# A change to a kernel

A Trainium2 kernel in raw Bass. Each change is traced through the code before it is run; then its result is given, and at the end why.

## The inputs

From the reference program:

~~~python
D_MODEL = 1024
BATCH = 1
SEQ = 512
DEPTH = 1
D_MIX = D_MODEL
MLSTM_WIDTH = D_MIX // 2
N_MLSTM_HEADS = 4
HEAD_DIM = MLSTM_WIDTH // N_MLSTM_HEADS
POOL_WIDTH = D_MIX - MLSTM_WIDTH
POOL_WINDOWS = (2, 4, 8, 16)
N_POOL_GROUPS = len(POOL_WINDOWS)
POOL_GROUP_DIM = POOL_WIDTH // N_POOL_GROUPS
CONV_WIDTH = 4
CHUNK = 64
D_FF = 2816
EPS = 1e-6
OFF_QK = 0
OFF_V = 2 * MLSTM_WIDTH
OFF_O = 3 * MLSTM_WIDTH
OFF_G = 4 * MLSTM_WIDTH
OFF_P = OFF_G + 2 * N_MLSTM_HEADS
D_IN_PROJ = OFF_P + POOL_WIDTH
kernel_name = "hymba_mlstm_pool_macaron"
_drawn_inputs = setup_inputs
def setup_inputs(seed: int = 0) -> dict:
    key = jax.random.key(seed)
    ks = jax.random.split(key, 24)
    nrm = lambda k, shape, scale: jax.random.normal(k, shape, jnp.float32) * scale
    gain = lambda k, shape: 1.0 + 0.1 * jax.random.normal(k, shape, jnp.float32)
    col_scale = jnp.ones((D_IN_PROJ,), jnp.float32).at[OFF_G:OFF_P].set(0.1)
    w_in = nrm(ks[5], (DEPTH, D_MODEL, D_IN_PROJ), D_MODEL ** -0.5) * col_scale
    b_i = nrm(ks[6], (DEPTH, N_MLSTM_HEADS), 0.1)
    b_f = jnp.linspace(3.0, 6.0, N_MLSTM_HEADS, dtype=jnp.float32)[None, :] + nrm(ks[7], (DEPTH, N_MLSTM_HEADS), 0.1)
    return {
        "x": nrm(ks[0], (BATCH, SEQ, D_MODEL), 1.0),
        "ffn1_norm": gain(ks[1], (DEPTH, D_MODEL)),
        "ffn1_w_gate": nrm(ks[2], (DEPTH, D_MODEL, D_FF), D_MODEL ** -0.5),
        "ffn1_w_up": nrm(ks[3], (DEPTH, D_MODEL, D_FF), D_MODEL ** -0.5),
        "ffn1_w_down": nrm(ks[4], (DEPTH, D_FF, D_MODEL), D_FF ** -0.5),
        "mix_norm": gain(ks[8], (DEPTH, D_MODEL)),
        "w_in": w_in,
        "b_gates": jnp.concatenate([b_i, b_f], axis=-1),
        "conv_w": nrm(ks[9], (DEPTH, CONV_WIDTH, 2 * MLSTM_WIDTH), CONV_WIDTH ** -0.5),
        "conv_b": nrm(ks[10], (DEPTH, 2 * MLSTM_WIDTH), 0.01),
        "mh_norm": gain(ks[11], (DEPTH, MLSTM_WIDTH)),
        "pool_w": nrm(ks[12], (DEPTH, N_POOL_GROUPS, POOL_GROUP_DIM, POOL_GROUP_DIM), POOL_GROUP_DIM ** -0.5),
        "pool_scale": gain(ks[13], (DEPTH, POOL_WIDTH)),
        "w_out": nrm(ks[14], (DEPTH, D_MIX, D_MODEL), D_MIX ** -0.5),
        "ffn2_norm": gain(ks[15], (DEPTH, D_MODEL)),
        "ffn2_w_gate": nrm(ks[16], (DEPTH, D_MODEL, D_FF), D_MODEL ** -0.5),
        "ffn2_w_up": nrm(ks[17], (DEPTH, D_MODEL, D_FF), D_MODEL ** -0.5),
        "ffn2_w_down": nrm(ks[18], (DEPTH, D_FF, D_MODEL), D_FF ** -0.5),
        "final_norm": gain(ks[19], (D_MODEL,)),
    }
def setup_inputs(seed=0):
    import zlib
    import numpy as np
    out = dict(_drawn_inputs(seed))
    spreads = {}
    factors = {'conv_b': 24.57}
    for name, (base, spread) in spreads.items():
        noise = np.random.default_rng([zlib.crc32(name.encode()), seed]).standard_normal(out[name].shape)
        drawn = base * np.exp(spread * noise) if base else spread * noise
        out[name] = __import__('jax').numpy.asarray(drawn.astype(out[name].dtype))
    for name, factor in factors.items():
        out[name] = (out[name] * factor).astype(out[name].dtype)
    return out
~~~

## The kernel

This version passes the check below. Parts that the changes do not touch are left out, as marked.

~~~python
from contextlib import ExitStack
import numpy as np
import concourse.bass as bass
from concourse import mybir
F32 = mybir.dt.float32
F32R = mybir.dt.float32r
I32 = mybir.dt.int32
ALU = mybir.AluOpType
ACT = mybir.ActivationFunctionType
P = 128
T = 512
D = 1024
# ... lines 13 to 15 left out
HEADS = 4
TB = T // P
# ... lines 18 to 38 left out
WO_UNIT = PL_UNIT + HEADS
# ... lines 40 to 46 left out
HALF = T // 2
KH = KD // 2
# ... lines 49 to 53 left out
SUMW = 64
# ... lines 55 to 63 left out
V_MEAN_D = V_BG + 1
# ... lines 65 to 67 left out
S_OFF = {0: 0, 1: 512, 3: 896, 2: 1024}
S_COLS = 1280
def build_layer(nc, weights, pool_w, x_t, vecs, consts, out):
    ctx = ExitStack()
    with ctx:
# ... lines 73 to 85 left out
        QK, VB, SC, PO, PW, NM, SEL = 0, 8, 12, 15, 17, 18, 19
# ... lines 87 to 90 left out
        ones = sb("ones", [P, P])
        mask = sb("mask", [P, P])
        rcol = sb("rcol", [P, TB])
        ycol = sb("ycol", [P, TB])
        tcol = sb("tcol", [P, TB])
        bcol = sb("bcol", [P, TB])
        acol = sb("acol", [P, TB])
        qcol = sb("qcol", [P, TB])
        dcol = sb("dcol", [P, TB])
        cols = sb("cols", [P, 2 * TB * HEADS])
        emcol = sb("emcol", [P, TB * HEADS])
        em2 = sb("em2", [P, TB * HEADS])
# ... lines 103 to 107 left out
        arena = sb("arena", [P, 6, T])
        key_sum = sb("key_sum", [P, T])
        ps = ctx.enter_context(nc.psum_tensor("ps", [P, 8, T], F32))
        ccol, mcol = cols[:, 0:TB * HEADS], cols[:, TB * HEADS:]
# ... lines 112 to 126 left out
        probs = arena[:, 0:3].rearrange("p a n -> p (a n)")[:, 0:S_COLS]
        r_diag, t1, sqn = arena[:, 3], arena[:, 4], arena[:, 5]
        r_all = (work[:, 4], work[:, 3])
        gate_of = (work[:, 0], work[:, 1])
        pool_u = (work[:, 2], work[:, 0])
        pool_sums = ((work[:, 3], work[:, 4]), (arena[:, 0], arena[:, 1]))
# ... lines 133 to 137 left out
        ps_num, ps_col, ps_rep = ps[:, 5], ps[:, 6], ps[:, 7]
# ... lines 139 to 168 left out
        g_dve, g_act, cm_made, cols_made = sem("g_dve"), sem("g_act"), sem("cm_made"), sem("cols_made")
        v_hi_made, v_made = sem("v_hi_made"), sem("v_made")
        o_scaled, o_made = sem("o_scaled"), sem("o_made")
        r_rep, r_copied, r_diag_made, e_made = sem("r_rep"), sem("r_copied"), sem("r_diag_made"), sem("e_made")
        sc_made, p_made, p_hi_made, p_split = sem("sc_made"), sem("p_made"), sem("p_hi_made"), sem("p_split")
        ks_step, ks_made = sem("ks_step"), sem("ks_made")
        num_made, sqn_made, t1_made, ms_h = sem("num_made"), sem("sqn_made"), sem("t1_made"), sem("ms_h")
        hcol_step, h_rep, hm_made = sem("hcol_step"), sem("h_rep"), sem("hm_made")
        mix_hi_made, mix_made = sem("mix_hi_made"), sem("mix_made")
        pu_made, win_step, pool_step, pool_done = sem("pu_made"), sem("win_step"), sem("pool_step"), sem("pool_done")
# ... lines 179 to 192 left out
        def factor(i, par, p):
            h = PLACE[i] + (par if i == 4 else 0)
            s = (AFTER[p] + h // 2) % SLOTS
            at = slice((h % 2) * T, (h % 2 + 1) * T)
# ... lines 197 to 204 left out
        def _(sp):
# ... lines 206 to 214 left out
            def load_block(p, s, j):
                n = SUP[p] + 2 * s + j // 2
                at = slice((j % 2) * T, (j % 2 + 1) * T)
# ... lines 218 to 256 left out
            for a in range(2):
                at = slice(a * HALF, (a + 1) * HALF)
# ... lines 259 to 269 left out
        def _(pe):
# ... lines 271 to 277 left out
            def column_block(n, seen, acc, before=None, m_hi=xg_hi, m_lo=xg_lo, plain=False, halves=False):
# ... lines 279 to 282 left out
                for k in range(KD):
# ... lines 284 to 288 left out
                    mm = three_passes(acc, *weight(n, k), hi, lo, k == 0, k == KD - 1)
                mm.then_inc(unit_used, 1)
            def first_units():
                for k in range(KD):
# ... lines 293 to 296 left out
                    for n in range(SLOTS):
                        mm = three_passes(ps[:, n], *weight(n, k), plain_x(k, 0), plain_x(k, 1), k == 0, k == KD - 1)
                        if k == KH - 1 and n == 0:
                            mm.then_inc(half_used, 1)
                        if k == KD - 1:
                            mm.then_inc(unit_used, 1)
            def spread_columns(dst, blocks):
                for tb in blocks:
                    mm = pe.matmul(dst[:, tb * P:(tb + 1) * P], ycol[:, tb:tb + 1].broadcast_to([P, P]), ident[:],
                                   start=True, stop=True)
                return mm
            def mean_columns(stage):
                pe.wait_ge(ssq_made, KD * (stage + 1))
                for tb in range(TB):
                    mm = pe.matmul(ps_rep[:, tb:tb + 1], ssq[:, tb * P:(tb + 1) * P],
                                   scalar_of(V_MEAN_D), start=True, stop=True)
                mm.then_inc(ms_made, 1)
            def replicate(stage):
                pe.wait_ge(col_step, STEPS * (stage + 1))
                spread_columns(ps_rep, range(TB)).then_inc(rep_made, 1)
            def ffn_up(base, p, stage, mean_at, rep_at):
# ... lines 318 to 336 left out
                def moving(i, k):
# ... lines 338 to 340 left out
                    at = slice(HALF, T) if i in (3, 5) else slice(0, HALF)
                    return xg_hi[:, k, at], xg_lo[:, k, at]
                def product(i, s, par, acc, first=False):
                    pe.wait_ge(f_lo[i], s + (SB[p] + 1))
                    hi, lo = factor(i, par, p)
                    for k in range(KH):
                        at = slice(k * P, (k + 1) * P)
# ... lines 348 to 350 left out
                        mm = pe.matmul(acc, lo[:, at], m_hi, start=False, stop=k == KH - 1, skip_group_check=True)
                    mm.then_inc(p_done[i], 1)
# ... lines 353 to 392 left out
            def down_block(base, p, out_stage, d, j):
                acc = ps[:, 2 + j % 2]
                pe.wait_ge(ssq_made, d + (KD * (out_stage + 1) - 1))
                for f in range(FB):
# ... lines 397 to 403 left out
                    mm = three_passes(acc, *weight(n, f % KD), act_hi[:, f], act_lo[:, f],
                                      f == 0, f == FB - 1)
                    if f % KD == KD - 1 or f == FB - 1:
                        mm.then_inc(unit_used, 1)
# ... lines 408 to 411 left out
            def last_blocks():
                def mean_of_half(a):
                    for tb in range(2 * a, 2 * a + 2):
                        at = slice(tb * P, (tb + 1) * P)
# ... lines 416 to 420 left out
                        mm = pe.matmul(ps_rep[:, tb:tb + 1], sq[1][:, at], scalar_of(V_MEAN_D), start=False, stop=True)
                    mm.then_inc(ms_made, 1)
# ... lines 423 to 429 left out
                for a in range(2):
                    at = slice(a * HALF, (a + 1) * HALF)
                    for f in range(FB):
# ... lines 433 to 439 left out
                        mm = three_passes(ps[:, 3 + 2 * a, 0:HALF], *weight(n, f % KD), act_hi[:, f, at], act_lo[:, f, at],
                                          f == 0, f == FB - 1)
                    mm.then_inc(last_made, 1)
                mean_of_half(1)
                spread_half(1)
            def mixer():
                def spread(h):
                    bank = ps[:, r_bank[h]]
                    if h == 1:
                        pe.wait_ge(v_made, 2)
                    elif h >= 2:
                        pe.wait_ge(r_copied, h)
                    if h == 3:
                        pe.wait_ge(hm_made, h - 2)
                    for part in neg_m:
                        mm = pe.matmul(bank, sel[:, h * P:(h + 1) * P], part, start=part is neg_m[0],
                                       stop=part is neg_m[1])
                    mm.then_inc(r_rep, 1)
                def scores(h):
                    if h == 0:
                        pe.wait_ge(cols_made, 2)
                        pe.wait_ge(r_copied, 1)
                        pe.wait_ge(u_made, 2 * HEADS)
                    else:
                        pe.wait_ge(p_made, h)
                    pe.wait_ge(qk_made, 2 * h + 2)
                    for S in range(TB):
                        w = T - S * P
                        keys, queries = slice(S * P, (S + 1) * P), slice(S * P, T)
                        mm = three_passes(ps_sc[:, S_OFF[S]:S_OFF[S] + w],
                                          act_hi[:, QK + 4 + h, keys], act_lo[:, QK + 4 + h, keys],
                                          act_hi[:, QK + h, queries], act_lo[:, QK + h, queries],
                                          True, True)
                    mm.then_inc(sc_made, 1)
                def values(h):
                    pe.wait_ge(p_split, h + 1)
                    if h == 0:
                        pe.wait_ge(v_made, TB)
                    else:
                        pe.wait_ge(t1_made, h)
                    for S in range(TB):
                        w = T - S * P
                        v = slice(h * P, (h + 1) * P)
                        at = slice(S_OFF[S], S_OFF[S] + w)
                        three_passes(ps_num[:, S * P:T], act_hi[:, VB + S, v], act_lo[:, VB + S, v],
                                          p_hi[:, at], p_lo[:, at], S == 0, S == TB - 1)
                        if S == 0:
                            pe.wait_ge(ks_made, h + 1)
                        mm = pe.matmul(ps_col[:, SUMW * S:SUMW * (S + 1)], key_sum[:, S * P:(S + 1) * P],
                                       ones[:, 0:SUMW], start=True, stop=True)
                    mm.then_inc(num_made, 1)
                def head_mean(h):
                    pe.wait_ge(sqn_made, h + 1)
                    pe.wait_ge(hcol_step, HSTEPS * h + 1)
                    for tb in range(TB):
                        mm = pe.matmul(ps_col[:, SUMW * TB + tb:SUMW * TB + tb + 1], sqn[:, tb * P:(tb + 1) * P],
                                       scalar_of(V_MEAN_H), start=True, stop=True)
                    mm.then_inc(ms_h, 1)
                def head_rep(h):
                    pe.wait_ge(hcol_step, HSTEPS * (h + 1))
                    pe.wait_ge(r_copied, min(h + 3, HEADS))
                    spread_columns(ps_rep, range(TB)).then_inc(h_rep, 1)
                def proj(i, mean_of=None, rep_of=None):
                    n = O_UNIT + i
                    if i == 1:
                        pe.wait_ge(v_made, 1)
                    elif 2 <= i < HEADS + 2:
                        pe.wait_ge(o_scaled, i - 1)
                    elif i >= HEADS + 2:
                        pe.wait_ge(pu_made, i - 1 - HEADS)
                    def before(k):
                        if i == 1 and k == 3:
                            values(0)
                            spread(2)
                        if mean_of is not None and k == MEAN_AT[i]:
                            head_mean(mean_of)
                        if k == 2 and rep_of is not None:
                            head_rep(rep_of)
                    column_block(n, n, ps[:, proj_bank(i)], before)
                def pool_mix(i):
                    g = HEADS - 1 - i
                    if i == 0:
                        pe.wait_ge(pw_made, 1)
                        pe.wait_ge(p_made, HEADS)
                    if i >= 2:
                        pe.wait_ge(pmx_made, i - 1)
                    pe.wait_ge(pool_made, i + 1)
                    at = slice(g * P, (g + 1) * P)
                    three_passes(ps[:, 2 + i % 2], act_hi[:, PW, at], act_lo[:, PW, at],
                                 act_hi[:, PO + i % 2], act_lo[:, PO + i % 2], True, True).then_inc(pm_made, 1)
                pe.wait_ge(x_new, KD - 1)
                column_block(MIX, MIX, ps[:, 2], lambda k: pe.wait_ge(xg_made, KD + k + 1))
                mean_columns(1)
                for n in range(MIX + 1, O_UNIT):
# ... lines 534 to 543 left out
                    for kk in range(2):
# ... lines 545 to 547 left out
                        for tb in range(TB):
                            xh = xg_hi[:, k, tb * P:(tb + 1) * P]
                            xl = xg_lo[:, k, tb * P:(tb + 1) * P]
                            mm = three_passes(ps[:, v_bank[tb]], xh, xl, wh, wl, k == 0, k == KD - 1)
                    mm.then_inc(unit_used, 1)
                    if i == 2:
                        pe.wait_ge(cm_made, 1)
                        pe.wait_ge(u_made, 6)
                        for what in range(2):
                            rows = arena[0:HEADS, 1 if what == 0 else 3]
                            for tb in range(TB):
                                at = 4 * (4 * what + tb)
                                mm = pe.transpose(ps[:, 3, at:at + 4], rows[:, tb * P:(tb + 1) * P],
                                                  ident[0:HEADS, 0:HEADS])
                        mm.then_inc(cols_made, 1)
# ... lines 563 to 581 left out
                def part(d, ks, first=False, last=False):
                    for k in ks:
                        if k >= HEADS:
                            pe.wait_ge(pmx_made, 2 * HEADS - k)
                        mm = three_passes(ps[:, 4 + d], *weight(WO_UNIT + d, k), act_hi[:, QK + k], act_lo[:, QK + k],
                                          first and k == ks[0], last and k == ks[-1])
                    if last:
                        mm.then_inc(unit_used, 1)
# ... lines 590 to 619 left out
        def _(act):
# ... lines 621 to 654 left out
            def ffn_up(base, p, stage):
                q = AFTER[p]
                def hi_of(i, s, par):
                    if i in (5, 6, 3, 7):
                        j = {5: 1, 6: 2, 7: 3, 3: 4}[i]
                        act.wait_ge(s_made[j], s + (SB[p] + 1))
                        src = s_sum[j]
                    else:
                        j = {1: 0, 2: 1, 4: 3}[i]
                        act.wait_ge(blk_in[j], s * 16 + 16 * (SB[p] + 1))
                        src = block_of(p, j)
                    act.activation(factor(i, par, p)[0], src, ACT.Copy).then_inc(f_hi[i], 1)
# ... lines 667 to 793 left out
            def last_gains():
                for a in range(2):
                    at = slice(a * HALF, (a + 1) * HALF)
# ... lines 797 to 799 left out
            def mixer():
                nxt = [MIX + SLOTS]
                def split_next():
                    split_hi(nxt[0], nxt[0], loads_of(nxt[0]))
                    nxt[0] += 1
                split_next()
                act.preload_act_table_set("natural_log_exp_and_others")
                fr = slice(32, 32 + HEADS)
# ... lines 808 to 812 left out
                act.activation(arena[fr, 1], arena[fr, 1], ACT.Ln, bias=ones[fr, 0:1]).then_inc(g_act, 1)
# ... lines 814 to 820 left out
                def copy_r(h):
                    act.wait_ge(r_rep, h + 1)
                    if h >= 2:
                        act.wait_ge(r_diag_made, h - 1)
                    act.activation(r_all[h % 2], ps[:, r_bank[h]], ACT.Copy).then_inc(r_copied, 1)
                pending = None
                for n in range(MIX + 1, V_UNIT[2]):
# ... lines 828 to 839 left out
                    split_next()
# ... lines 841 to 845 left out
                act.wait_ge(cols_made, 2)
                act.activation(emcol[:], mcol, ACT.Exp, scale=-1.0).then_inc(cols_made, 1)
# ... lines 848 to 850 left out
                def weights_of(h):
                    act.wait_ge(r_copied, h + 1)
                    if h == 0:
                        act.wait_ge(cols_made, 2)
                    else:
                        act.wait_ge(p_split, h)
                        act.wait_ge(ks_made, h)
                    for S in range(TB - 1):
                        act.activation(probs[:, S_OFF[S] + P:S_OFF[S] + T - S * P],
                                       r_all[h % 2][:, (S + 1) * P:T], ACT.Exp,
                                       bias=ccol[:, 4 * S + h:4 * S + h + 1])
                    act.wait_ge(r_diag_made, h + 1)
                    for S in range(TB):
                        ins = act.activation(probs[:, S_OFF[S]:S_OFF[S] + P], r_diag[:, S * P:(S + 1) * P],
                                             ACT.Exp, bias=ccol[:, 4 * S + h:4 * S + h + 1])
                    ins.then_inc(e_made, 1)
                def probs_hi(h):
                    act.wait_ge(p_made, h + 1)
                    if h >= 1:
                        act.wait_ge(num_made, h)
                    act.activation(p_hi, probs, ACT.Copy).then_inc(p_hi_made, 1)
                def square_num(h):
                    act.wait_ge(num_made, h + 1)
# ... lines 874 to 879 left out
                def pool_hi(i):
# ... lines 881 to 883 left out
                    act.activation(act_hi[:, PO + i % 2], pool_sums[i % 2][(HEADS - i) % 2], ACT.Copy).then_inc(pool_hi_made, 1)
# ... lines 885 to 890 left out
                for tb in range(TB):
# ... lines 892 to 897 left out
                split_next()
                split_next()
# ... lines 900 to 902 left out
                for h in range(HEADS):
                    if h:
# ... lines 905 to 907 left out
                        if h == 1:
                            split_next()
# ... lines 910 to 914 left out
                    if h:
                        split_next()
                        mixed_hi(h - 1)
                        square_num(h)
                split_next()
                mixed_hi(HEADS - 1)
                split_next()
                pool_hi(0)
                split_next()
                pool_hi(1)
                pool_mixed_hi(0)
                pool_hi(2)
                split_next()
                pool_mixed_hi(1)
                pool_hi(3)
                pool_mixed_hi(2)
                pool_mixed_hi(3)
                assert nxt[0] == WO_UNIT + SLOTS
            for k in range(KD):
                act.wait_ge(first_in[k], 16)
                act.activation(first_w(w_hi, k), first4[:, k].rearrange("p (a n) -> p a n", n=P), ACT.Copy
                               ).then_inc(first_hi if k < KD - SLOTS else hi_made, 1)
                if k == 0:
                    act.wait_ge(vec_in, 16)
                prep_x(k, 0)
            for d in range(POOL_SQ, KD):
                square_x(d, 0)
            ffn_up(UPP1, 0, 0)
            out_blocks(DN1, DN_UNITS, 1)
            mixer()
            out_blocks(WO_UNIT, 1, 2)
            ffn_up(UPP2, 1, 2)
            out_blocks(DN2, DN_UNITS, 3)
        @block.gpsimd
        def _(pool):
            for i, t in enumerate((ident, ones, mask)):
                pool.dma_start(t[:], consts[i]).then_inc(const_in, 16)
            for d in range(POOL_SQ):
                pool.wait_ge(x_in[d], 16)
                if d == 0:
                    pool.tensor_tensor(ssq, x[:, d], x[:, d], ALU.mult).then_inc(ssq_made, 1)
                    continue
                pool.tensor_tensor(sq[d % 2], x[:, d], x[:, d], ALU.mult).then_inc(pool_sq, 1)
                pool.wait_ge(pool_sq, d)
                pool.wait_ge(ssq_made, d)
                pool.tensor_tensor(ssq, ssq, sq[d % 2], ALU.add).then_inc(ssq_made, 1)
# ... lines 961 to 1001 stand in the diff
                pool.tensor_tensor(x[:, d, 0:HALF], x[:, d, 0:HALF], rinv[:, 0:HALF], ALU.mult).then_inc(ya_made, 1)
        @block.vector
        def _(dve):
            def split_lo(k, seen):
                dve.wait_ge(hi_made, seen + 1)
                dve.tensor_tensor(w_lo[:, k % SLOTS], raw[:, k % RAWS], f32(w_hi[:, k % SLOTS]),
                                  ALU.subtract).then_inc(lo_made, 1)
            def split_xg(d, stage):
                dve.wait_ge(xhi_made, KD * stage + d + 1)
                hi, lo = (xg_hi[:, d], xg_lo[:, d]) if stage == 1 else (plain_x(d, 0), plain_x(d, 1))
                dve.scalar_tensor_tensor(lo, x[:, d], scalar_of(V_GAIN + stage * KD + d),
                                         f32(hi), ALU.mult, ALU.subtract).then_inc(xg_made, 1)
            def add_square(d, stage):
                n = KD * stage + d
                dve.wait_ge(sq_made, n - POOL_SQ + 1)
                if d == 0:
                    dve.wait_ge(ssq_zero, stage)
                else:
                    dve.wait_ge(ssq_made, n)
                dve.tensor_tensor(ssq, ssq, sq[n % 2], ALU.add).then_inc(ssq_made, 1)
            def clear_squares(stage):
                dve.wait_ge(ms_made, stage)
                dve.memset(ssq, 0.0).then_inc(ssq_zero, 1)
            def rsqrt(step, count, c=slice(0, TB)):
                def then(ins):
                    nonlocal count
                    ins.then_inc(step, 1)
                    count += 1
                    dve.wait_ge(step, count)
                then(dve.tensor_scalar(ycol[:, c].bitcast(I32), acol[:, c].bitcast(I32), -0.5, RSQRT_SEED, ALU.mult, ALU.add))
                then(dve.scalar_tensor_tensor(tcol[:, c], ycol[:, c], -RSQRT_A, acol[:, c], ALU.mult, ALU.mult))
                then(dve.tensor_tensor(tcol[:, c], tcol[:, c], ycol[:, c], ALU.mult))
                then(dve.scalar_tensor_tensor(ycol[:, c], tcol[:, c], RSQRT_A * RSQRT_B, ycol[:, c], ALU.add, ALU.mult))
                then(dve.tensor_tensor(tcol[:, c], acol[:, c], ycol[:, c], ALU.mult))
                then(dve.tensor_tensor(tcol[:, c], tcol[:, c], ycol[:, c], ALU.mult))
                then(dve.tensor_scalar(bcol[:, c], tcol[:, c], 0.375, -1.25, ALU.mult, ALU.add))
                then(dve.tensor_tensor(bcol[:, c], bcol[:, c], tcol[:, c], ALU.mult))
                then(dve.scalar_tensor_tensor(ycol[:, c], bcol[:, c], 1.875, ycol[:, c], ALU.add, ALU.mult))
                return count
            def inverse_rms(stage, c=slice(0, TB)):
                base = STEPS * stage
                dve.wait_ge(ms_made, stage + 1)
                dve.tensor_scalar(acol[:, c], ps_rep[:, c], EPS, None, ALU.add).then_inc(col_step, 1)
# ... lines 1045 to 1053 left out
            def terms(p, k):
# ... lines 1055 to 1065 left out
                dve.tensor_tensor(t2, t3, b11, ALU.add).then_inc(t_step, 1)
# ... lines 1067 to 1076 left out
            def ffn_up(base, p, stage):
                q = AFTER[p]
                def sum_1(s):
                    dve.wait_ge(blk_in[2], s * 16 + 16 * (SB[p] + 1))
                    dve.wait_ge(blk_in[3], s * 16 + 16 * (SB[p] + 1))
                    dve.tensor_tensor(s_sum[1], block_of(p, 2), block_of(p, 3), ALU.add).then_inc(s_made[1], 1)
# ... lines 1083 to 1098 left out
                def lo_of(i, s, par):
                    src = {1: block_of(p, 0), 2: block_of(p, 1), 4: block_of(p, 3),
# ... lines 1101 to 1103 left out
                    dve.tensor_tensor(lo, src, f32(hi), ALU.subtract).then_inc(f_lo[i], 1)
# ... lines 1105 to 1120 left out
                def gate(s, par):
                    dve.wait_ge(p_done[3], s + (SB[p] + 1))
                    dve.wait_ge(u2_copied, s + (SB[p] + 1))
                    dve.tensor_tensor(g_half[1], ps_c[par], u2_sb[par], ALU.add).then_inc(c12_made, 1)
# ... lines 1125 to 1133 left out
                def corner_11(s, par):
# ... lines 1135 to 1137 left out
                    dve.tensor_tensor(g_half[0], ps_a, p1_sb[par], ALU.add).then_inc(c11_made, 1)
                def corner_22(s, par):
# ... lines 1140 to 1142 left out
                    dve.tensor_tensor(u_half[1], ps_b[par], p5_sb[par], ALU.add).then_inc(c22_made, 1)
# ... lines 1144 to 1236 left out
            def out_blocks(base, per, stage, acc_of, scaled):
                for d in range(KD if stage < 3 else KD - 1):
# ... lines 1239 to 1243 left out
                    if scaled:
                        dve.tensor_tensor(work[:, d % 2], acc_of(d), rinv[:], ALU.mult).then_inc(y_scaled, 1)
                        dve.wait_ge(y_scaled, KD * (stage == 3) + d + 1)
                        dve.scalar_tensor_tensor(x[:, d], work[:, d % 2], 0.5, x[:, d],
                                                 ALU.mult, ALU.add).then_inc(x_new, 1)
                    else:
                        dve.tensor_tensor(x[:, d], acc_of(d), x[:, d], ALU.add).then_inc(x_new, 1)
# ... lines 1251 to 1260 left out
            def mixer():
                nxt = [MIX + SLOTS]
                def split_next():
                    split_lo(nxt[0], nxt[0])
                    nxt[0] += 1
                inverse_rms(1)
                take_rinv(1)
                R = slice(0, HEADS)
                fr = slice(32, 32 + HEADS)
                gsc, lf = arena[:, 0], arena[:, 2]
                def gates_in():
                    dve.tensor_tensor(arena[0:36, 0], ps[0:36, 2], rinv[0:36, :], ALU.mult).then_inc(g_dve, 1)
                    dve.wait_ge(g_dve, 1)
                    dve.tensor_scalar(lf[fr], gsc[fr], vec[fr, V_BG:V_BG + 1], 0.0, ALU.add, ALU.min).then_inc(g_dve, 1)
                    dve.tensor_scalar(gsc[R], gsc[R], vec[R, V_BG:V_BG + 1], None, ALU.add).then_inc(g_dve, 1)
                B, M, m = arena[R, 1], arena[R, 5], arena[R, 3]
                def gates_then(ins, count):
                    ins.then_inc(g_dve, 1)
                    dve.wait_ge(g_dve, count)
                def gates_first():
                    dve.wait_ge(g_dve, 3)
                    dve.wait_ge(g_act, 3)
                    gates_then(dve.tensor_tensor(lf[fr], lf[fr], arena[fr, 1], ALU.subtract), 4)
                    gates_then(dve.tensor_copy(lf[R], lf[fr]), 5)
                    gates_then(dve.tensor_tensor_scan(B, lf[R], lf[R], 0.0, ALU.add, ALU.min), 6)
                    gates_then(dve.tensor_tensor(B, gsc[R], B, ALU.subtract), 7)
                def gates_second():
                    gates_then(dve.tensor_tensor_scan(M, B, B, 0.0, ALU.max, ALU.max), 8)
                    gates_then(dve.tensor_scalar(neg_m[0], M, -1.0, None, ALU.mult), 9)
                    dve.scalar_tensor_tensor(neg_m[1], M, -1.0, f32(neg_m[0]), ALU.mult, ALU.subtract)
                    for h in range(HEADS):
                        dve.tensor_scalar(sel[:, h * P:(h + 1) * P], ones[R, :], ident[R, h:h + 1], None, ALU.mult)
                    dve.tensor_tensor_scan(m, lf[R], gsc[R], 0.0, ALU.add, ALU.max).then_inc(cm_made, 1)
                def taps(i):
                    b = i // 2 + HEADS * (i % 2)
                    u, a = work[:, i % 2], work[:, 2 + i % 2]
                    dve.wait_ge(u_made, i + 1)
                    dve.wait_ge(conv0, i + 1)
                    for back in range(1, 4):
                        ins = dve.scalar_tensor_tensor(a[:, back:T], u[:, 0:T - back],
                                                       scalar_of(V_CONVW + 4 * b + 3 - back), a[:, back:T],
                                                       ALU.mult, ALU.add)
                        if back < 3:
                            ins.then_inc(conv_step, 1)
                            dve.wait_ge(conv_step, 2 * i + back)
                    ins.then_inc(conv_done, 1)
                def qk_lo(i):
                    b = i // 2 + HEADS * (i % 2)
# ... lines 1309 to 1314 stand in the diff
                for n in range(MIX + 1, V_UNIT[2]):
                    if n in QK_UNIT:
                        i = QK_UNIT.index(n)
                        dve.wait_ge(unit_used, n + 1)
                        dve.tensor_tensor(work[:, i % 2], ps[:, qk_bank[i % 3]], rinv[:], ALU.mult).then_inc(u_made, 1)
                    if pending is not None:
                        taps(pending)
                    if n < QK_UNIT[7]:
                        split_next()
                        if pending is not None:
                            qk_lo(pending)
                    pending = i if n in QK_UNIT else None
                    if n == V_UNIT[0]:
                        gates_first()
                    if n == V_UNIT[1]:
                        gates_second()
                dve.wait_ge(cols_made, 1)
# ... lines 1332 to 1337 stand in the diff
                dve.scalar_tensor_tensor(em2[:], emcol[:], EPS, emcol[:], ALU.mult, ALU.mult).then_inc(cols_made, 1)
                def gate(h):
                    dve.wait_ge(unit_used, O_UNIT + h + 1)
                    dve.tensor_tensor(gate_of[h % 2], ps[:, proj_bank(h)], rinv[:], ALU.mult).then_inc(o_scaled, 1)
                def probs_of(h):
                    dve.wait_ge(sc_made, h + 1)
                    dve.wait_ge(e_made, h + 1)
                    dve.tensor_tensor(probs, probs, ps_sc, ALU.mult).then_inc(p_made, 1)
                def probs_lo(h):
                    dve.wait_ge(p_made, h + 1)
                    dve.wait_ge(p_hi_made, h + 1)
                    dve.tensor_tensor(p_lo, probs, f32(p_hi), ALU.subtract).then_inc(p_split, 1)
                def head_columns(h):
                    dve.wait_ge(num_made, h + 1)
                    count = HSTEPS * h
                    def then(ins):
                        nonlocal count
                        ins.then_inc(hcol_step, 1)
                        count += 1
                        dve.wait_ge(hcol_step, count)
                    then(dve.tensor_copy(qcol[:], ps_col[:, 0:SUMW * TB:SUMW]))
                    then(dve.scalar_tensor_tensor(dcol[:], qcol[:], EPS, qcol[:], ALU.mult, ALU.mult))
                    if h == 0:
                        dve.wait_ge(cols_made, 4)
                    then(dve.tensor_tensor(dcol[:], dcol[:], em2[:, h:16:4], ALU.max))
                def head_product(h):
                    dve.wait_ge(sqn_made, h + 1)
                    dve.wait_ge(o_made, h + 1)
                    if h >= 1:
                        dve.wait_ge(mix_made, h)
                    dve.scalar_tensor_tensor(t1, ps_num, scalar_of(V_MH + h), gate_of[h % 2],
                                             ALU.mult, ALU.mult).then_inc(t1_made, 1)
                def head_rsqrt(h):
                    count = HSTEPS * h + 3
                    dve.wait_ge(ms_h, h + 1)
                    dve.scalar_tensor_tensor(acol[:], ps_col[:, SUMW * TB:SUMW * TB + TB], TINY, dcol[:],
                                             ALU.add, ALU.add).then_inc(hcol_step, 1)
                    dve.wait_ge(hcol_step, count + 1)
                    rsqrt(hcol_step, count + 1)
                def mixed(h):
                    dve.wait_ge(h_rep, h + 1)
                    dve.tensor_tensor(t1, t1, ps_rep, ALU.mult).then_inc(hm_made, 1)
                def mixed_lo(h):
                    dve.wait_ge(hm_made, h + 1)
                    dve.wait_ge(mix_hi_made, h + 1)
                    dve.tensor_tensor(act_lo[:, QK + h], t1, f32(act_hi[:, QK + h]),
                                      ALU.subtract).then_inc(mix_made, 1)
                def pool_in(i):
                    dve.wait_ge(unit_used, PL_UNIT + i + 1)
                    dve.tensor_tensor(pool_u[i % 2], ps[:, proj_bank(HEADS + i)], rinv[:], ALU.mult).then_inc(pu_made, 1)
                def pool_mean(i):
                    g = HEADS - 1 - i
                    u, s, dst = pool_u[i % 2], pool_sums[i % 2][g % 2], pool_sums[i % 2][(g + 1) % 2]
                    dve.wait_ge(win_step, sum(HEADS - k for k in range(i + 1)))
                    dve.wait_ge(pu_made, i + 1)
                    inv = vec[:, V_INV + MAXWIN * g:V_INV + MAXWIN * (g + 1)]
                    dve.tensor_tensor(dst[:, 0:MAXWIN], s[:, 0:MAXWIN], inv, ALU.mult).then_inc(pool_step, 1)
                    dve.scalar_tensor_tensor(dst[:, MAXWIN:T], s[:, MAXWIN:T], 1.0 / WINDOWS[g], u[:, MAXWIN:T],
                                             ALU.mult, ALU.subtract)
                    dve.wait_ge(pool_step, i + 1)
                    dve.tensor_tensor(dst[:, 0:MAXWIN], dst[:, 0:MAXWIN], u[:, 0:MAXWIN],
                                      ALU.subtract).then_inc(pool_done, 1)
                def pool_lo(i):
                    dve.wait_ge(pool_done, i + 1)
                    dve.wait_ge(pool_hi_made, i + 1)
                    dve.tensor_tensor(act_lo[:, PO + i % 2], pool_sums[i % 2][(HEADS - i) % 2],
                                      f32(act_hi[:, PO + i % 2]), ALU.subtract).then_inc(pool_made, 1)
                def pool_mixed_lo(i):
                    g = HEADS - 1 - i
                    dve.wait_ge(pmx_hi, i + 1)
# ... lines 1408 to 1420 stand in the diff
                for h in range(HEADS):
                    if h:
                        head_product(h - 1)
                        if h % 2 == 1:
                            head_rsqrt(h - 1)
                            probs_lo(h)
                        else:
# ... lines 1428 to 1434 stand in the diff
                    if h == 1:
# ... lines 1436 to 1441 stand in the diff
                        mixed(h - 1)
                    if h:
                        split_next()
                        mixed_lo(h - 1)
                    if h >= 2:
                        head_columns(h)
                head_product(HEADS - 1)
# ... lines 1449 to 1472 stand in the diff
                assert nxt[0] == WO_UNIT + SLOTS
            def last_block():
                d = KD - 1
                for a in range(2):
                    at = slice(a * HALF, (a + 1) * HALF)
                    dve.wait_ge(last_made, a + 1)
                    dve.tensor_tensor(work[:, 0, at], ps[:, 3 + 2 * a, 0:HALF], rinv[:, at], ALU.mult).then_inc(y_scaled, 1)
                    dve.wait_ge(y_scaled, 2 * KD + a)
                    dve.scalar_tensor_tensor(x[:, d, at], work[:, 0, at], 0.5, x[:, d, at],
                                             ALU.mult, ALU.add).then_inc(last_x, 1)
                    dve.wait_ge(last_x, a + 1)
                    if a == 0:
                        dve.wait_ge(ssq_made, 4 * KD - 2)
                    dve.tensor_tensor(sq[1][:, at], x[:, d, at], x[:, d, at], ALU.mult).then_inc(last_sq, 1)
                    inverse_rms(3 + a, slice(2 * a, 2 * a + 2))
                    dve.wait_ge(rep_made, 4 + a)
                    if a == 0:
                        dve.tensor_copy(rinv[:, at], ps[:, 6, at]).then_inc(last_rinv, 1)
                        for k in range(KH):
                            dve.wait_ge(gained, k + 1)
                            dve.tensor_tensor(x[:, k, at], x[:, k, at], ps[:, 6, at], ALU.mult).then_inc(yb_made, 1)
                for d in range(KD):
                    dve.wait_ge(gained, d + 1 if d < KD - 1 else KD + 1)
                    dve.tensor_tensor(x[:, d, at], x[:, d, at], ps[:, 6, at], ALU.mult).then_inc(y_made, 1)
            dve.memset(zeros, 0.0).then_inc(zeros_made, 1)
            for k in range(KD):
                dve.wait_ge(*((first_hi, k + 1) if k < KD - SLOTS else (hi_made, k - KD + SLOTS + 1)))
                dve.tensor_tensor(first_w(w_lo, k), first4[:, k].rearrange("p (a n) -> p a n", n=P), f32(first_w(w_hi, k)),
                                  ALU.subtract).then_inc(first_lo if k < KD - SLOTS else lo_made, 1)
                if k == 0:
                    dve.wait_ge(vec_in, 16)
                split_xg(k, 0)
            dve.wait_ge(const_in, 16 * 3)
            for d in range(POOL_SQ, KD):
                add_square(d, 0)
            ffn_up(UPP1, 0, 0)
            out_blocks(DN1, DN_UNITS, 1, lambda d: ps[:, 2 + d % 2], True)
            mixer()
# ... lines 1511 to 1521 left out
def kernel(**inputs):
# ... lines 1523 to 1565 left out
    for g, win in enumerate(WINDOWS):
        at = V_INV + MAXWIN * g
        vecs[:, at:at + MAXWIN] = (1.0 / np.minimum(np.arange(1, MAXWIN + 1), win)).astype(np.float32)
    causal = np.arange(P)[:, None] <= np.arange(P)[None, :]
    consts = np.stack([np.eye(P), np.ones((P, P)), np.where(causal, 0.0, -1e30)]).astype(np.float32)
# ... lines 1571 to 1578 left out
~~~

## The check

Each version is built for the chip and then run in the instruction-level simulator with its race detector on. The run must end, and the outputs must be finite and agree with the reference within bounds. A version can fail by a data race, a semaphore race, a deadlock, NaN or inf, wrong values, a read of memory that it has not written, or a refusal by the build. The simulator fills memory that was never written with NaN and refuses most reads of bytes that still belong to an earlier tile. The race detector takes semaphore waits and drains, with what follows from them, as order. Queue order serves between TensorE's matmuls and transposes, except in the row-tile case below; on another engine it does not order a compute instruction's write after an earlier compute instruction's read, whatever the distance. It also counts as data races, when nothing orders them, two engines on one PSUM bank and 32-partition quadrant, reads included; two matmuls from different row tiles of one tiling mode into one bank and quadrant; and two Pool instructions in which different Q7 cores both read or both write the same 16 partitions, the cores being counted from each operand's start partition. A wait on an engine's compute instruction covers its earlier compute instructions. Most reads of SBUF or PSUM bytes last written under another tensor's name are refused, padding included.

## Change 1, to the kernel above

~~~diff
--- before.py
+++ after.py
@@ -961,41 +961,6 @@
             pool.wait_ge(const_in, 16 * 3)
             pool.wait_ge(unit_used, DN1 + 1)
             pool.dma_start(arena[:, 4], pool_w).then_inc(pw_in, 16)
-            for h in range(HEADS):
-                pool.wait_ge(r_copied, h + 1)
-                if h == 0:
-                    pool.wait_ge(cols_made, 1)
-                else:
-                    pool.wait_ge(e_made, h)
-                for S in range(TB):
-                    at = slice(S * P, (S + 1) * P)
-                    ins = pool.tensor_tensor(r_diag[:, at], r_all[h % 2][:, at], mask[:], ALU.add)
-                ins.then_inc(r_diag_made, 1)
-                pool.wait_ge(p_made, h + 1)
-                if h >= 1:
-                    pool.wait_ge(num_made, h)
-                pool.tensor_copy(key_sum[:, 0:P], probs[:, 0:P])
-                pool.tensor_tensor(key_sum[:, P:T], probs[:, P:T], probs[:, S_OFF[1]:S_OFF[1] + 3 * P],
-                                   ALU.add).then_inc(ks_step, 1)
-                for S in (2, 3):
-                    pool.wait_ge(ks_step, (TB - 2) * h + S - 1)
-                    add = pool.tensor_tensor(key_sum[:, S * P:T], key_sum[:, S * P:T],
-                                             probs[:, S_OFF[S]:S_OFF[S] + T - S * P], ALU.add)
-                    add.then_inc(ks_step if S == 2 else ks_made, 1)
-            win = 0
-            for i in range(HEADS):
-                g = HEADS - 1 - i
-                pool.wait_ge(pu_made, i + 1)
-                src = pool_u[i % 2]
-                for s in range(g + 1):
-                    dst = pool_sums[i % 2][s % 2]
-                    sh = 1 << s
-                    if s > 0:
-                        pool.wait_ge(win_step, win)
-                    pool.tensor_copy(dst[:, 0:sh], src[:, 0:sh])
-                    pool.tensor_tensor(dst[:, sh:T], src[:, sh:T], src[:, 0:T - sh], ALU.add).then_inc(win_step, 1)
-                    win += 1
-                    src = dst
             pool.wait_ge(last_rinv, 1)
             for d in range(KH, KD):
                 pool.wait_ge(gained, d + 1)
@@ -1309,6 +1274,13 @@
                     dve.wait_ge(qk_hi_made, i + 1)
                     dve.scalar_tensor_tensor(act_lo[:, QK + b], work[:, 2 + i % 2], K_SCALE if i % 2 else 1.0,
                                              f32(act_hi[:, QK + b]), ALU.mult, ALU.subtract).then_inc(qk_made, 1)
+                def diagonal(h):
+                    dve.wait_ge(r_copied, h + 1)
+                    if h >= 1:
+                        dve.wait_ge(e_made, h)
+                    dve.tensor_tensor(r_diag.rearrange("p (a n) -> p a n", n=P),
+                                      r_all[h % 2].rearrange("p (a n) -> p a n", n=P),
+                                      mask[:].unsqueeze(1).broadcast_to([P, TB, P]), ALU.add).then_inc(r_diag_made, 1)
                 gates_in()
                 split_next()
                 pending = None
@@ -1332,6 +1304,7 @@
                 dve.tensor_copy(cols[:], ps[:, 3, 0:2 * TB * HEADS]).then_inc(cols_made, 1)
                 taps(7)
                 qk_lo(6)
+                diagonal(0)
                 split_next()
                 qk_lo(7)
                 dve.wait_ge(cols_made, 3)
@@ -1408,13 +1381,42 @@
                     dve.scalar_tensor_tensor(act_lo[:, QK + HEADS + g], ps[:, 2 + i % 2], scalar_of(V_PSC + g),
                                              f32(act_hi[:, QK + HEADS + g]), ALU.mult, ALU.subtract
                                              ).then_inc(pmx_made, 1)
+                def keys_of(h):
+                    dve.wait_ge(p_made, h + 1)
+                    if h >= 1:
+                        dve.wait_ge(num_made, h)
+                    dve.tensor_copy(key_sum[:, 0:P], probs[:, 0:P])
+                    dve.tensor_tensor(key_sum[:, P:T], probs[:, P:T], probs[:, S_OFF[1]:S_OFF[1] + 3 * P],
+                                      ALU.add).then_inc(ks_step, 1)
+                    for S in (2, 3):
+                        dve.wait_ge(ks_step, (TB - 2) * h + S - 1)
+                        add = dve.tensor_tensor(key_sum[:, S * P:T], key_sum[:, S * P:T],
+                                                probs[:, S_OFF[S]:S_OFF[S] + T - S * P], ALU.add)
+                        add.then_inc(ks_step if S == 2 else ks_made, 1)
+                win = 0
+                def windows(i):
+                    nonlocal win
+                    g = HEADS - 1 - i
+                    src = pool_u[i % 2]
+                    dve.wait_ge(pu_made, i + 1)
+                    for s in range(g + 1):
+                        dst = pool_sums[i % 2][s % 2]
+                        sh = 1 << s
+                        if s > 0:
+                            dve.wait_ge(win_step, win)
+                        dve.tensor_copy(dst[:, 0:sh], src[:, 0:sh])
+                        dve.tensor_tensor(dst[:, sh:T], src[:, sh:T], src[:, 0:T - sh], ALU.add).then_inc(win_step, 1)
+                        win += 1
+                        src = dst
                 probs_of(0)
+                keys_of(0)
                 for tb in range(TB):
                     dve.wait_ge(v_hi_made, tb + 1)
                     dve.scalar_tensor_tensor(act_lo[:, VB + tb], ps[:, v_bank[tb]], rcol[:, tb:tb + 1],
                                              f32(act_hi[:, VB + tb]), ALU.mult, ALU.subtract).then_inc(v_made, 1)
                 probs_lo(0)
                 split_next()
+                diagonal(1)
                 split_next()
                 dve.wait_ge(pw_hi_made, 1)
                 dve.tensor_tensor(act_lo[:, PW], arena[:, 4], f32(act_hi[:, PW]), ALU.subtract).then_inc(pw_made, 1)
@@ -1428,7 +1430,10 @@
                             probs_lo(h)
                             head_rsqrt(h - 1)
                     if h == 1:
+                        diagonal(2)
                         split_next()
+                    if h == 2:
+                        diagonal(3)
                     gate(h)
                     if h == 0:
                         head_columns(0)
@@ -1436,6 +1441,7 @@
                         mixed(0)
                     if h + 1 < HEADS:
                         probs_of(h + 1)
+                        keys_of(h + 1)
                     if h == 1:
                         head_columns(1)
                     if h >= 2:
@@ -1449,24 +1455,28 @@
                 head_rsqrt(HEADS - 1)
                 pool_in(0)
                 split_next()
+                windows(0)
                 mixed(HEADS - 1)
                 mixed_lo(HEADS - 1)
                 pool_in(1)
-                split_next()
                 pool_mean(0)
                 pool_lo(0)
+                split_next()
+                windows(1)
                 pool_in(2)
-                split_next()
                 pool_mean(1)
                 pool_lo(1)
+                split_next()
                 pool_mixed_lo(0)
+                windows(2)
                 pool_mean(2)
                 pool_lo(2)
                 pool_in(3)
+                windows(3)
+                pool_mean(3)
+                pool_lo(3)
                 split_next()
                 pool_mixed_lo(1)
-                pool_mean(3)
-                pool_lo(3)
                 pool_mixed_lo(2)
                 pool_mixed_lo(3)
                 clear_squares(2)
~~~

### Trace

1. Hunks in order.
   - The Pool loops for `r_diag`, `key_sum` and the pooling windows go, with their waits.
   - `diagonal(h)` appears on Vector: reads `r_all[h % 2]` (work 4 or 3) and `mask`, writes `r_diag` (arena 3), increments `r_diag_made`.
   - `diagonal(0)` lands after `qk_lo(6)`.
   - `keys_of` (`key_sum`, `ks_step`, `ks_made`) and `windows` (`pool_sums`, `win_step`) appear on Vector.
   - `keys_of(0)` follows `probs_of(0)`; `diagonal(1)` stands between two `split_next()`.
   - `diagonal(2)` and `diagonal(3)` come before `gate(1)` and `gate(2)`.
   - `keys_of(h + 1)` follows `probs_of(h + 1)`.
   - The tail places `windows(0..3)` and moves three `split_next()`, and moves mean 3 and lo 3 forward.

2. Are the operands of `diagonal` legal? Both data views are [128, 4, 128]. The mask is [128, 1, 128] broadcast with step 0 over the four blocks, so each block gets the same causal mask as the removed loop. All operands are SBUF and start at partition 0, so the quadrant hang that the Trainium skill's VectorE page describes does not arise. Vector waited for `const_in` 48 before the mixer. The arithmetic agrees.

3. Is arena 3 free for `diagonal(0)`? Its last contents are `m`, written by the scan that increments `cm_made`. PE waits for `cm_made`, transposes rows from arena 3 and increments `cols_made`. Vector ran `dve.wait_ge(cols_made, 1)` earlier. Both the write and the PE read are ordered before the new write.

4. Later trips of `diagonal`: h = 1, 2, 3 wait for `e_made` 1, 2, 3. `e_made` sits on ACT's last exp of the head, which reads `r_diag`, and ACT had waited for `r_diag_made`. The old write and read are both covered. The source is covered by `r_copied` h + 1. In reverse, `copy_r(2)` overwrites work 4 after `r_diag_made` 1 and `copy_r(3)` overwrites work 3 after `r_diag_made` 2. No data race here.

5. `keys_of(h)`: it waits for `p_made` h + 1, its own engine's product. The first add brings `ks_step` to 2h + 1; the S = 2 trip waits for 2h + 1 and makes 2h + 2; S = 3 waits for 2h + 2 and makes `ks_made` h + 1. For h = 0 the values are 1, 2; for h = 3, 7, 8. The columns 0:128 copy is disjoint from the adds. PE waits for `ks_made` before `key_sum`, and a wait covers the earlier copy. Rewriting for h >= 1 waits for `num_made` h, after PE's reads. ACT's next write of `probs` waits for `ks_made` h and `p_split` h. Closed.

6. Does `keys_of(h + 1)` block Vector too early? At h = 0 it wants `num_made` 1, already met by `head_columns(0)`. At h = 1 it wants `num_made` 2, which the next call `head_columns(1)` wanted anyway. At h = 2 it wants `num_made` 3 ahead of `mixed(1)`. `values(2)` needs `p_split` 3, `t1_made` 2 and `ks_made` 3, all issued before. The only printed PE wait for `hm_made` is in `spread(3)`, for 1, which `mixed(0)` supplies at h = 1. No printed cycle.

7. Can a `diagonal` wait form a cycle? `diagonal(0)` needs `r_copied` 1, from `spread(0)`. Counting splits back from the assertion, with 11 after the unit loop, the lows are done through O_UNIT - 4 + SLOTS; with at least three slots every unit before O_UNIT is ready. `diagonal(1)` needs `r_copied` 2; `spread(1)` wants `v_made` 2, issued earlier in Vector's queue. `diagonal(2)` needs `spread(2)`, which stands in `proj(1)` after `values(0)`; `values(0)` wants `p_split` 1, `v_made` 4, `ks_made` 1, all earlier. `diagonal(3)` needs `spread(3)`, whose waits `r_copied` 3 and `hm_made` 1 are met at h = 1. ACT's calls of `copy_r` and the place of `spread(3)` are in omitted lines, so a cycle through an ACT wait for `o_scaled` cannot be tested.

8. `windows(0)`: g = 3, writes work 3, 4, 3, 4. Trips 1, 2, 3 wait for `win_step` 1, 2, 3, so each read of the previous sum and each overwrite of an older one is ordered. `pool_mean(0)` wants 4. Then i = 1 ends at 7, i = 2 at 9, i = 3 at 10, equal to the sums 4, 4+3, 4+3+2, 4+3+2+1.

9. Are work 3 and 4 free at `windows(0)`? Diagonals 2 and 3 read them; their `r_diag_made` reached ACT, and ACT's `e_made` 4 was awaited in `probs_of(3)`. ACT's own reads are covered by the same wait.

10. Is arena 0 free at `windows(1)`? `probs_lo(3)` and `keys_of(3)` feed `p_split` 4 and `ks_made` 4, PE's `values(3)` waits for both, and `head_columns(3)` waits for `num_made` 4. ACT's copy is covered by `p_hi_made` 4. Closed.

11. Reuse by i = 2, 3: `pool_lo(0)` reads work 3, and `windows(2)` rewrites it. `windows(2)` waits for `pu_made` 3, incremented by `pool_in(2)` later on Vector's queue than `pool_lo(0)`; the check counts a wait as covering the earlier instructions. ACT's read is covered by `pool_hi_made` 1. The same holds for i = 3 through `pu_made` 4 and `pool_hi_made` 2. `pool_in(2)` overwrites work 2 after `pool_done` 1, and `pool_in(3)` work 0 after `pool_done` 2.

12. Moved splits: call the last four A to D. B now follows `pool_lo(0)`, which needs `pool_hi(0)`; ACT has B's high part before that, so the wait is met. C follows `pool_lo(1)`; ACT's C stands before `pool_hi(1)` and its slot is freed by unit PL_UNIT + 2, awaited in `pool_in(2)` anyway. D now follows `pool_lo(3)`, which needs `pool_hi(3)`, behind `pool_mixed_hi(1)`, hence `pool_mix(1)`. `pool_mix(1)` itself needs `pool_made` 2 and the conditions of i = 0, all earlier. Only a PE use of unit D before `pool_mix(1)` would close a cycle; PE's order there is omitted.

13. Pool's remaining work: `last_rinv` is incremented by Vector after all mixer work, and `gained` follows, so losing Pool's middle waits opens nothing visible. The semaphores `r_diag_made`, `ks_step`, `ks_made` and `win_step` each still have one incrementing engine, now Vector.

14. Weighing: every new access closes on a printed wait. The riskiest access is `windows(2)` over work 3, closed by `dve.wait_ge(pu_made, i + 1)`. The remaining risk is a deadlock through omitted ACT or PE order, around `diagonal(1..3)` or split D. No printed line shows one, so the forecast is a pass.

Verdict before the run: it passes the check (chance of passing: 77 in 100).

### Result

The version passed the check. It also gave the right result on a Trainium2 chip.

## Why change 1 passed

A near version failed with a data race:

~~~text
RaceCondition: Single-core race (core 0)
WRITE(arena) without proper synchronization with prior op READ(arena) which is PE instruction #2638, but this WRITE is only synchronized with PE instructions through #2625.
Prior Instruction I-1684 :  PE Matmult wait:S[ks_made]>=1 out=[dt.float32@ps_set+3072:[[4096, 128], [1, 64]]] in=[dt.float32@ones_set:[[128, 128], [1, 64]], dt.float32@arena_set:[[3072, 128], [1, 128]]] start_tensor_calc=True stop_tensor_calc=True tile_size=(128, 128) tile_position=(0, 0) 
[cut]
~~~

From that version to this one:

~~~diff
--- before.py
+++ after.py
@@ -486,6 +486,6 @@
                         if S == 0:
                             pe.wait_ge(ks_made, h + 1)
-                        keys = key_sum[:, S * P:(S + 1) * P] if S else probs[:, 0:P]
-                        mm = pe.matmul(ps_col[:, SUMW * S:SUMW * (S + 1)], keys, ones[:, 0:SUMW], start=True, stop=True)
+                        mm = pe.matmul(ps_col[:, SUMW * S:SUMW * (S + 1)], key_sum[:, S * P:(S + 1) * P],
+                                       ones[:, 0:SUMW], start=True, stop=True)
                     mm.then_inc(num_made, 1)
                 def head_mean(h):
@@ -1386,4 +1386,5 @@
                     if h >= 1:
                         dve.wait_ge(num_made, h)
+                    dve.tensor_copy(key_sum[:, 0:P], probs[:, 0:P])
                     dve.tensor_tensor(key_sum[:, P:T], probs[:, P:T], probs[:, S_OFF[1]:S_OFF[1] + 3 * P],
                                       ALU.add).then_inc(ks_step, 1)
~~~

The easiest break is head 0's block `probs[:, 0:P]`, which is arena 0, columns 0 to 127. ACT's `weights_of(1)` writes it again after waiting for `r_copied`, `p_split` 1, `ks_made` 1 and `r_diag_made` 2. None of these tells ACT that PE has finished `values(0)`.

In this version `dve.tensor_copy(key_sum[:, 0:P], probs[:, 0:P])` moves the block out first, and PE reads only `key_sum`. The copy precedes the add that raises `ks_made` on Vector, and by the check's rule a wait on that add covers it. Thus `ks_made` 1 means the key sums no longer need `probs`. `key_sum` itself is rewritten only after `num_made`.

The near version let the S = 0 matmul read `probs[:, 0:P]` directly. Its message names that PE read, I-1684: arena input, 128 columns, `wait:S[ks_made]>=1`. The write was synchronized only through PE #2625, not #2638. The message does not name the writer; it is likely ACT's head 1 diagonal `Exp`, since `ks_made` then only lets PE begin the read.

The deciding rule, from the check, is that a write needs a semaphore path from the earlier read on another engine. The remaining moved work passed both simulator and chip.

The trace in hindsight. Step 5 decided it: `key_sum` is complete at `ks_made`, is rewritten only after `num_made`, and `probs` is rewritten only after `ks_made` and `p_split`. It did not spell out that the copy is what keeps PE's column sum off `probs`; step 14 ranked `windows(2)` as riskier.

One step is false. Step 1, "moves three `split_next()`": the diff removes two such lines and adds two.

Step 7 left a cycle through `o_scaled` open, and step 12 one through split D; both rested on omitted ACT or PE lines. The passing run shows no such deadlock.

To carry over. When a producer's semaphore also permits its source buffer to be overwritten, check that every later consumer reads the producer's copy and not the source, or that the overwriting engine also waits for that consumer, as ACT does with `p_split`; here `ks_made` is safe only because PE reads `key_sum` alone for the column sums.
